# A change to a kernel

A Trainium2 kernel in raw Bass. Each change is traced through the code before it is run; then its result is given, and at the end why.

## The inputs

From the reference program:

~~~python
D_MODEL = 1024
BATCH = 1
SEQ = 512
DEPTH = 1
DEC_BATCH = 8
DEC_SEQ = 8
PAST_LEN = 4096
PAGE_SIZE = 128
CHUNK = 128
A_GROUPS = 4
A_WIDTH = 1024
A_GDIM = A_WIDTH // A_GROUPS
DN_HEADS = 8
DN_KDIM = 128
DN_VDIM = 128
DN_QK = DN_HEADS * DN_KDIM
DN_V = DN_HEADS * DN_VDIM
DN_CONV_CH = 2 * DN_QK + DN_V
CONV_W = 4
DN_CHUNK = 64
N_GROUPS = 4
EXP_PER_GROUP = 8
N_EXPERTS = N_GROUPS * EXP_PER_GROUP
TOP_K = 2
D_EXPERT = 256
N_MOD = 6
EPS = 1e-6
IN_SIZES = (A_WIDTH, A_WIDTH, DN_CONV_CH, DN_V, DN_HEADS, DN_HEADS, D_MODEL, D_MODEL)
IN_WIDTH = A_WIDTH * 2 + DN_CONV_CH + DN_V + DN_HEADS * 2 + D_MODEL * 2
kernel_name = 'hybrid_gmlp_gdn_hmoe_step'
~~~

The reference program's inputs, by name, type and shape:

~~~text
x_prompt: float32 [1, 512, 1024]
x_sample: float32 [8, 8, 1024]
c_prompt: float32 [1, 1024]
c_sample: float32 [8, 1024]
state_conv: float32 [1, 8, 3, 3072]
state_delta: float32 [1, 8, 8, 128, 128]
w_ada: float32 [1, 1024, 6144]
b_ada: float32 [1, 6144]
norm1: float32 [1, 1024]
norm2: float32 [1, 1024]
w_in: float32 [1, 1024, 8208]
conv_w: float32 [1, 4, 3072]
a_log: float32 [1, 8]
dt_bias: float32 [1, 8]
dn_norm: float32 [1, 128]
ln_v_w: float32 [1, 1024]
ln_v_b: float32 [1, 1024]
w_s: float32 [1, 4, 128, 128]
b_s: float32 [1, 4, 128]
w_pa: float32 [1, 1024, 1024]
w_pb: float32 [1, 1024, 1024]
w_o: float32 [1, 1024, 1024]
w_rg: float32 [1, 1024, 4]
b_rg: float32 [1, 4]
w_re: float32 [1, 1024, 32]
b_re: float32 [1, 32]
w_e_gate: float32 [1, 4, 8, 1024, 256]
w_e_up: float32 [1, 4, 8, 1024, 256]
w_e_down: float32 [1, 4, 8, 256, 1024]
final_norm: float32 [1024]
~~~

## The kernel

This version passes the check below. Parts that the changes do not touch are left out, as marked.

~~~python
import math
import numpy as np
import concourse.bass as bass
from concourse import mybir
from contextlib import ExitStack, contextmanager
F32 = mybir.dt.float32
BF16 = mybir.dt.bfloat16
I32 = mybir.dt.int32
U32 = mybir.dt.uint32
U16 = mybir.dt.uint16
ALU = mybir.AluOpType
ACT = mybir.ActivationFunctionType
AX = mybir.AxisListType
D = 1024
KC = D // 128
SEQ = 512
NB, NS = 8, 8
TOK = SEQ + NB * NS
HALF = TOK // 2
NT = 5
ROWS = [128] * 4 + [NB * NS]
# ... lines 22 to 24 left out
GW = 512
# ... lines 26 to 29 left out
def tile_cols(t):
    return slice(128 * t, 128 * t + ROWS[t])
def load_ada_half(sp, w_ada, i, h, to, arrived):
    for b in range(2):
        col = D * b + 512 * h
        sp.dma_start(to.rearrange("p (c b n) -> p c b n", c=4, b=2)[:, :, b],
                     w_ada[512 * i:512 * i + 512, col:col + 512].rearrange("(c p) n -> p c n", p=128)).then_inc(arrived, 16)
class Stream:
    def __init__(self, nc, ctx, ins):
        self.ring = ctx.enter_context(nc.sbuf_tensor("w_ring", [128, 2, KC, GW], F32))
# ... lines 40 to 42 left out
        def add(name, w, col, width=GW):
            self.at[name] = len(self.src)
            self.src.append((w[:, col:col + width].rearrange("(c p) n -> p c n", p=128), width))
        for name, col, n in (("zv", 1024, 2), ("zu", 0, 2)):
            for j in range(n):
                add(f"{name}{j}", w_in, col + GW * j)
        for j in (2, 3, 0, 1, 4, 5):
            add(f"qkv{j}", w_in, 2048 + GW * j)
        for j in range(2):
            add(f"zz{j}", w_in, 5120 + GW * j)
        for gate, col, w in (("ga", 6160, ins["w_pa"][0]), ("gb", 7184, ins["w_pb"][0])):
            for j in range(2):
                add(f"{gate}{j}", w_in, col + GW * j)
                add(f"{gate}p{j}", w, GW * j)
        add("o0", ins["w_o"][0], 0)
    def load(self, sp, n, free=None):
# ... lines 59 to 75 left out
    def sem(name):
        mine.append(nc.alloc_semaphore(name=name))
        return mine[-1]
# ... lines 79 to 92 left out
def build_ident(nc, m, step):
    g = nc.gpsimd
    step(g.memset(m.ident[:, :], 0.0))
    step(g.affine_select(out=m.ident[:, :], in_=m.ident[:, :], compare_op=ALU.not_equal, fill=1.0, base=0, pattern=[[-1, 128]],
# ... lines 97 to 99 left out
def build_constants(nc, m, step):
    g = nc.gpsimd
    def keep(ap, pattern, base, mult, op=ALU.is_ge, fill=0.0):
        step(g.affine_select(out=ap, in_=ap, compare_op=op, fill=fill, base=base, pattern=pattern,
# ... lines 104 to 116 left out
def phase_front(nc, m, ins, outs, st, psum):
    with ExitStack() as ctx:
        sb = lambda name, shape, dt=F32: ctx.enter_context(nc.sbuf_tensor(name, shape, dt))
        sem = ctx.enter_context(semaphores(nc))
        wada = sb("w_ada_slots", [128, 2, KC, GW])
        c9 = sb("c9", [9, D])
        cT = sb("cT", [128, KC, 32])
        bada = sb("bada", [128, 12, 128])
        mod = sb("mod", [128, 12, 128])
# ... lines 126 to 131 left out
        xt = sb("xt", [128, NT, D])
        T = nc.alloc_sbuf_tensor_at("zu_T", [128, 4, 4, HALF], F32, offset=xt_at)
        sq = sb("x_sq", [128, D])
        ss = sb("x_ss", [128, NT])
        rs = sb("x_rs", [128, NT])
        vn = sb("vn", [128, NT, D])
        lnw, lnb = sb("lnw", [128, D]), sb("lnb", [128, D])
# ... lines 139 to 145 left out
        rstd = sb("v_rstd", [128, NT])
# ... lines 147 to 149 left out
        S = nc.alloc_sbuf_tensor_at("zu_S", [128, 2, 4, 128], F32, offset=srow_at)
# ... lines 151 to 155 left out
        s1, xsq, xrs, xsc, xtr, xev = sem("pT_done"), sem("x_squared"), sem("x_rstd"), sem("x_scaled"), sem("x_tr"), sem("x_ev")
# ... lines 157 to 166 left out
        early, late = slice(0, HALF), slice(HALF, TOK)
# ... lines 168 to 173 left out
        def load_ada(sp, j):
            sp.dma_start(wada[:, j % 2], w_ada[:, GW * j:GW * j + GW].rearrange("(c p) n -> p c n", p=128)).then_inc(aslot[j % 2], 16)
        with nc.Block() as block:
            @block.sync
            def _(sp):
# ... lines 179 to 198 left out
                for q in range(4):
                    sp.dma_start(m.mod_dram.rearrange("r (j q c) -> q r j c", q=4, c=128)[q][:, 4:12],
                                 mod[32 * q:32 * q + 9, 4:12]).then_inc(modst, 16)
# ... lines 202 to 204 left out
            def _(pool):
# ... lines 206 to 213 left out
                g.memset(ss[:, :], 1.0).then_inc(init, 1)
# ... lines 215 to 217 left out
                for t in range(NT):
                    pool.wait_ge(xsq, t + 1)
                    q = rs[:, t:t + 1]
                    g.tensor_scalar(q, ss[:, t:t + 1], 1.0 / D, EPS, ALU.mult, ALU.add).then_inc(xstep, 1)
# ... lines 222 to 225 left out
                g.tensor_scalar(rstd[:, :], mv[:, :, 1], EPS, None, ALU.add).then_inc(rsd, 1)
                pool.wait_ge(rsd, 1)
                g.tensor_tensor(rstd[:, :], rstd[:, :], m.half[:, 0:NT], ALU.pow).then_inc(rsd, 1)
# ... lines 229 to 237 left out
            def _(act):
# ... lines 239 to 241 left out
                for t in range(4):
                    act.dma_start(xt[:, t, :], ins["x_prompt"][0, tile_cols(t), :]).then_inc(xloaded[t], 16)
                act.dma_start(xt[0:64, 4, :], ins["x_sample"].rearrange("b s d -> (b s) d")).then_inc(xloaded[4], 16)
# ... lines 245 to 250 left out
                for t in range(NT):
                    act.wait_ge(xloaded[t], 16)
                    if t:
                        act.wait_ge(xsq, t)
                    a.activation(sq[0:ROWS[t], :], xt[0:ROWS[t], t, :], ACT.Square, accum_out=ss[0:ROWS[t], t:t + 1]).then_inc(xsq, 1)
                    if t == 0:
                        act.wait_ge(init, 2)
                        for q in range(4):
                            act.dma_start(bada[32 * q:32 * q + 9, 0:4].rearrange("p (h k) c -> p h (k c)", h=2),
                                          ins["b_ada"][0, D * (q // 2):D * (q // 2) + D].rearrange("(h x n) -> x h n", h=2, x=2)[q % 2].partition_broadcast(9)).then_inc(bloaded, 16)
# ... lines 261 to 271 left out
                for i, (j, t) in enumerate(ZV_ORDER):
                    act.wait_ge(vmm, i + 1)
                    a.activation(vn[0:ROWS[t], t, GW * j:GW * j + GW], psum[zv_rows(j, t), zv_bank(i), :], ACT.Gelu).then_inc(vev, 1)
# ... lines 275 to 289 left out
                for i in range(PAIRS):
                    c = PLAIN + 2 * i
                    act.wait_ge(zmm, 7 * i + 1)
                    a.copy(m.aT[:, c, early], zu_bank(i, 0)).then_inc(p1d, 1)
# ... lines 294 to 297 left out
            def _(pe):
# ... lines 299 to 312 left out
                def mod_transposes(h):
                    pe.wait_ge(adaev, 2 * h + 2)
                    for k in (2 * h, 2 * h + 1):
                        last = te.transpose(psum[:, 6, 128 * k:128 * k + 128], mod[:, k, :], m.ident[:, :])
# ... lines 317 to 349 left out
                def zv_half(t, h):
                    if t == 2 and h == 0:
                        pe.wait_ge(xev, 5)
                    for c in range(4 * h, 4 * h + 4):
                        if t == 0:
                            pe.wait_ge(hod if c % 2 else hev, c // 2 + 1)
                        last = te.matmul(psum[:, zv_bank(t), :], m.hT[:, c, tile_cols(t)], zv0[:, c, :], start=c == 0, stop=c == KC - 1)
# ... lines 357 to 368 left out
                for i, (j, t) in enumerate(ZV_ORDER):
# ... lines 370 to 373 left out
                    elif i == 5:
# ... lines 375 to 377 left out
                        for c in range(KC):
                            for k, w in enumerate((zv0, zv1)):
                                last = te.matmul(psum[zv_rows(k, 4), k, :], m.hT[:, c, tile_cols(4)], w[:, c, :],
                                                 start=c == 0, stop=c == KC - 1, tile_position=(0, 64 * k))
                        last.then_inc(vmm, 2)
                    else:
                        pe.wait_ge(vev, i - 1)
                        for c in range(KC):
                            last = te.matmul(psum[:, zv_bank(i), :], m.hT[:, c, tile_cols(t)], zv1[:, c, :], start=c == 0, stop=c == KC - 1)
# ... lines 387 to 440 left out
                for c in range(KC):
# ... lines 442 to 444 left out
                    for t in range(4):
                        te.matmul(psum[:, c % 2, tile_cols(t)], vn[:, t, cs], wmT[:, c // 2, :], start=True, stop=True)
                    te.matmul(psum[:, 6 + c % 2, 0:64], vn[0:64, 4, cs], wmTn[:, c // 2, :], start=True, stop=True).then_inc(smm, 1)
            @block.vector
            def _(dve):
# ... lines 450 to 453 left out
                def add_bias(j):
                    bank = (4 if j < 9 else 6) + j % 2
                    dve.wait_ge(adamm, j + 1)
                    v.tensor_tensor(mod[:, j, :], psum[:, bank, 0:128], bada[:, j, :], ALU.add).then_inc(adaev, 1)
# ... lines 458 to 460 left out
                def keep_x(t):
                    dve.wait_ge(xtr, t + 1)
                    b = 2 + 2 * (t % 2)
                    v.tensor_copy(m.hT[:, :, tile_cols(t)].rearrange("p (a c) t -> p a c t", a=2),
# ... lines 465 to 479 left out
                def modulate(h):
                    ks, cs = slice(2 * h, 2 * h + 2), slice(4 * h, 4 * h + 4)
                    dve.wait_ge(adamm, 2 * h + 2)
                    v.tensor_tensor(mod[:, ks, :].rearrange("p m c -> p (m c)"), psum[:, 7, 256 * h:256 * h + 256],
# ... lines 484 to 536 left out
                def pair_sums(i):
                    c = PLAIN + 2 * i
                    a0, a1, b0, b1 = m.aT[:, c, early], m.aT[:, c, late], m.aT[:, c + 1, early], m.aT[:, c + 1, late]
# ... lines 540 to 567 left out
                for t in range(NT):
                    r = ROWS[t]
                    dve.wait_ge(vev, 7 + t if t < 4 else 6)
                    for j in range(2):
                        last = v.bn_stats(stats[0:r, t, j, :], vn[0:r, t, GW * j:GW * j + GW])
# ... lines 573 to 582 left out
                for t in range(NT):
                    r = ROWS[t]
                    v.tensor_scalar(vn[0:r, t, :], vn[0:r, t, :], mv[0:r, t, 0:1], rstd[0:r, t:t + 1],
# ... lines 586 to 625 left out
def phase_mid(nc, m, ins, outs, st, psum):
    with ExitStack() as ctx:
        sem = ctx.enter_context(semaphores(nc))
        two = lambda name: [sem(f"{name}_{g}") for g in range(2)]
        base, zz_base = m.mid_base, m.zz_base
        def at(name, shape, offset, dt=F32, start=None):
            return nc.alloc_sbuf_tensor_at(name, shape, dt, offset=(base if start is None else start) + offset)
# ... lines 633 to 712 left out
        qT = lambda t, hh: qkvT[:, hh, tile_cols(t)]
        kT = lambda t, hh: qkvT[:, H + hh, tile_cols(t)]
        vT = lambda t, hh: qkvT[:, 2 * H + hh, tile_cols(t)]
# ... lines 716 to 720 left out
        on_of = lambda t, g: qkvT[0:ROWS[t], hs(g), tile_cols(t)] if t < NEW else qkvT[0:64, hs(g), 0:128]
# ... lines 722 to 752 left out
        with nc.Block() as block:
# ... lines 754 to 818 left out
            def _(pool):
                p = nc.gpsimd
                p.memset(wba[:, :, :], 0.0).then_inc(init, 1)
                p.memset(m.ss[:, :, :], 1.0).then_inc(init, 1)
# ... lines 823 to 827 left out
                for q in range(4):
                    p.affine_select(out=sel[:, :], in_=sel[:, :], compare_op=ALU.not_equal, fill=1.0, base=-32 * q, pattern=[[-1, 16]],
# ... lines 830 to 839 left out
                def gates():
                    pool.wait_ge(qsq, 8)
                    pool.wait_ge(aprep, 8)
                    sk = m.ss[:, :, H:2 * H]
# ... lines 844 to 852 left out
                def scales():
                    pool.wait_ge(qsq, 16)
                    step(p.tensor_scalar(rr[:, :, H:2 * H], m.ss[:, :, 0:H], EPS, None, ALU.add))
# ... lines 856 to 907 left out
            def _(act):
# ... lines 909 to 922 left out
                def square(n):
# ... lines 924 to 926 left out
                    for t in range(4):
                        cs = slice(128 * t, 128 * t + 128)
                        a.activation(sqb[:, cs], psum[:, 4, cs], ACT.Square, accum_out=m.ss[:, t, CH[n]:CH[n] + 1])
                    a.activation(sqn[:, :], psum[0:64, 5, 0:128], ACT.Square, accum_out=m.ss[0:64, 4, CH[n]:CH[n] + 1]).then_inc(qsq, 1)
# ... lines 931 to 1081 left out
                def square_o(t):
                    for g in G2:
# ... lines 1084 to 1086 left out
                        a.activation(sq_of(t)[0:ROWS[t], hs(g)], on_of(t, g), ACT.Square).then_inc(sqd[g], 1)
# ... lines 1088 to 1113 left out
            def _(pe):
                te = nc.tensor
                def qk_transposes(n):
# ... lines 1117 to 1119 left out
                    for t in range(NT):
                        last = te.transpose(psum[0:ROWS[t], 4 + t // 4, 128 * (t % 4):128 * (t % 4) + 128], qkvT[:, CH[n], tile_cols(t)], m.ident[:, :])
# ... lines 1122 to 1135 left out
                def between(n):
# ... lines 1137 to 1144 left out
                    if n == 2:
                        pe.wait_ge(baev, 1)
                        pe.wait_ge(init, 10)
                        for t in range(NT):
                            last = te.matmul(psum[0:ROWS[t], 6, 16 * t:16 * t + 16], baT[:, tile_cols(t)], sel[:, :], start=True, stop=True)
# ... lines 1150 to 1436 left out
            def _(dve):
# ... lines 1438 to 1611 left out
                def gate(t):
                    rows = ROWS[t]
                    for g in G2:
                        dve.wait_ge(otr[g], t + 1)
                        z = zzT[:, hs(g), tile_cols(t)]
# ... lines 1617 to 1697 left out
ORDER = (0, 4, 1, 2, 3)
POS = {t: p for p, t in enumerate(ORDER)}
PROWS = [ROWS[t] for t in ORDER]
EARLY_POS = 3
# ... lines 1702 to 1708 left out
class Region:
    def __init__(self, nc, offset):
        self.nc, self.offset = nc, offset
    def __call__(self, name, shape, dt=F32):
        x = self.nc.alloc_sbuf_tensor_at(name, shape, dt, offset=self.offset)
        size = 2 if dt == BF16 else 4
        for n in shape[1:]:
            size *= n
        self.offset += -(-size // 32) * 32
        return x
def expert_memory(nc, m):
    ring = m.ring_base
    weights = lambda name, offset: nc.alloc_sbuf_tensor_at(name, [128, 2, 2, KC, DE], F32, offset=offset)
    rows = lambda name, offset: nc.alloc_sbuf_tensor_at(name, [128, 2, 2, D], F32, offset=offset)
    m.spare = (ring + 49152, ring + 83968)
    base = m.merge_base = m.q_base
    m.gu = [weights("w_gate_up0", ring + 51200), weights("w_gate_up1", ring + 16384),
            weights("w_gate_up2", base)]
    m.wd = [rows("w_down0", base + 32768), rows("w_down1", ring), rows("w_down2", base + 103616), rows("w_down3", base + 87232)]
    m.kept_rows = base
    m.y_base, m.gu_base = ring, ring + 51200
# ... lines 1730 to 1737 stand in the diff
        self.gmax, self.gsum, self.gx = small("gmax", [128, NT]), small("gsum", [128, NT]), small("gx", [128, NT, NG])
        self.gone, self.pen, self.mx = small("gone", [128, NT, NG]), small("pen", [128, NT, NG]), small("mx", [128, NT])
        self.mv, self.both = small("mv", [128, 2, NT]), small("both", [128, NT, NE], BF16)
        self.v = small("slot_value", [128, 2, NT])
        assert small.offset <= m.spare[0] + 2048
        self.em = Region(nc, m.spare[1] + 4096)("em", [128, NT, NE])
        keep = Region(nc, m.merge_base + 49152)
# ... lines 1745 to 1757 stand in the diff
        self.split = sem("r_parts")
        self.table_done, self.weight_logits = sem("table_done"), sem("r_weight_logits")
        self.n = 0
        self.strict, self.onesb, self.odd = m.rcb[:, 0:128], m.rcb[:, 128:256], m.rcb[:, 276:308]
        self.low = m.rcb[:, 256:266].rearrange("p (k t) -> p k t", k=2)
        self.high = m.rcb[:, 266:276].rearrange("p (k t) -> p k t", k=2)
def choose_experts(nc, dve, m, r, lo, hi, part):
    v = nc.vector
    n = hi - lo
    at = slice(lo, hi)
    def step(i):
        r.n += 1
        i.then_inc(r.step, 1)
        dve.wait_ge(r.step, r.n)
    bc = lambda x, k: x.unsqueeze(2).broadcast_to([128, n, k])
    tt = lambda out, a, b, op: step(v.tensor_tensor(out, a, b, op))
    glog, elog = m.logits[:, at, 0:NG], m.logits[:, at, NG:36].rearrange("p t (g e) -> p t g e", g=NG)
    gmax, gone, pen, mx, em = r.gmax[:, at], r.gone[:, at, :], r.pen[:, at, :], r.mx[:, at], r.em[:, at, :]
    def first_of(out, k):
        tt(out, out, m.rc[:, 0:k].unsqueeze(1).broadcast_to([128, n, k]), ALU.mult)
        step(v.tensor_reduce(mx, out, AX.X, ALU.max))
# ... lines 1779 to 1801 left out
    for x, part in enumerate((r.high, r.low)):
        for k in range(2):
            last = v.tensor_tensor(r.parts[:, x, k, at, :], r.onehot_step[:, k, at, :],
                                   part[:, k, at].unsqueeze(2).broadcast_to([128, hi - lo, NE // 2]), ALU.mult)
def slot_rows_of(nc, dve, m, r, lo, hi, counts):
    v = nc.vector
    at, n = slice(lo, hi), hi - lo
    def step(i):
        r.n += 1
        i.then_inc(r.step, 1)
        dve.wait_ge(r.step, r.n)
    dve.wait_ge(r.counted, 1 if lo == 0 else 2)
    for k in range(2):
        i = v.tensor_tensor(r.prod[:, k, at, :], r.one[:, k, at, :], counts.rearrange("p (t e) -> p t e", e=NE), ALU.mult)
        if k:
            step(i)
    for k in range(2):
        i = v.tensor_reduce(r.v[:, k, at], r.prod[:, k, at, :], AX.X, ALU.add)
        if k:
            step(i)
    for k in range(2):
# ... lines 1823 to 1828 stand in the diff
    sg = sb(18432, "gate_sig", [128, 4, TOK])
    tmp = sb(27648, "pair_sums", [128, 2, 4, HALF])
    Taz = m.Taz
    m.ints = sb(50688, "ints", [128, 128], I32)
    ss, rstd = sb(96256, "x2_ss", [128, NT + 1]), sb(96288, "x2_rstd", [128, NT])
    wr = Region(nc, m.spare[0])("w_router", [128, KC, 36])
    S = sb(51200, "S_weights", [128, 2, 3, 4, 128])
    Th = sb(63488, "T_h", [128, 3, 4, HALF])
    wo1 = sb(63488, "w_o_second", [128, KC, GW])
    modp = sb(79872, "mod_prompt", [128, 3, D])
    n2 = sb(92160, "norm2b", [128, D])
    junk = sb(18432, "x2_sq_out", [128, D], BF16)
    xs = sb(20480, "x2_step", [128, 2, GW])
    h2 = sb(24576, "h2", [128, 2, D])
    modn = sb(51200, "mod_new", [128, 3, D])
    h2T = Region(nc, m.spare[1])("h2T", [128, KC, 128])
    xld, mld, nld, rld = sem("x2_loaded"), sem("mod_loaded"), sem("mod_new_loaded"), sem("router_loaded")
    gev, mev, init = sem("gate_ev"), sem("m_ev"), sem("m_init")
    prod, win, sd, td, hd = sem("pair_mm"), sem("pair_sum"), sem("S_done"), sem("T_done"), sem("T_h_done")
    p1d = sem("p1_kept")
    omm, oev, x2d, sc2 = sem("o_mm"), sem("o_ev"), sem("x2_done"), sem("sc2_done")
    xsq, rsd, hsc, h2d, h2tr, h2ev, h2st = (sem(n) for n in ("x2_sq", "x2_rs", "h2_scaled", "h2_done", "h2_tr", "h2T_done", "h2_stored0"))
    h2st = [h2st, sem("h2_stored1")]
# ... lines 1852 to 1857 stand in the diff
    first = st.at["ga0"]
    mod = lambda p: modn if ORDER[p] == 4 else modp
    PAIRS = 14
    tile_of = lambda i: i // 2 + 1
    gate = lambda i: tile_of(i) % 2 == 0
    gev_after = lambda i: 4 + 2 * sum(gate(k) for k in range(i + 1))
    mev_after = lambda i: sum((0 if gate(k) else 2 if tile_of(k) < 4 else 4) for k in range(i + 1))
    mixer = lambda q: m.aT if q < 4 else m.zzT
    half = token_half
# ... lines 1867 to 1872 stand in the diff
                sp.dma_start(wo1[:, :, :], ins["w_o"][0][:, GW:].rearrange("(c p) n -> p c n", p=128)).then_inc(o1ld, 16)
        sp.wait_ge(prod, 7 * PAIRS)
        load_gate_up(sp, m, ins, 0, (0, 1))
        sp.wait_ge(win, 7 * PAIRS)
        sp.wait_ge(mev, mev_after(PAIRS - 1))
        load_down(sp, m, ins, 0, (0, 1))
# ... lines 1879 to 1897 stand in the diff
        p.memset(m.logits[:, :, :], 0.0).then_inc(init, 1)
        n = [0]
        def step(i):
            n[0] += 1
            i.then_inc(rconst, 1)
            pool.wait_ge(rconst, n[0])
        route_constants(nc, m, step)
        pool.wait_ge(prod, 84)
        pool.dma_start(wr[:, :, 0:NG], ins["w_rg"][0].rearrange("(c p) n -> p c n", p=128)).then_inc(rld, 16)
        pool.dma_start(wr[:, :, NG:36], ins["w_re"][0].rearrange("(c p) n -> p c n", p=128)).then_inc(rld, 16)
        pool.dma_start(m.rbias[:, 0:NG], ins["b_rg"][0].partition_broadcast(128)).then_inc(rld, 16)
        pool.dma_start(m.rbias[:, NG:36], ins["b_re"][0].partition_broadcast(128)).then_inc(rld, 16)
        pool.wait_ge(prod, 7 * PAIRS)
        p.memset(r.ones[:, :], 1.0).then_inc(init, 1)
        for t in range(NT):
            pool.wait_ge(xsq, t + 1)
            q = rstd[:, t:t + 1]
            p.tensor_scalar(q, ss[:, t:t + 1], 1.0 / D, EPS, ALU.mult, ALU.add).then_inc(rsd, 1)
            pool.wait_ge(rsd, 2 * t + 1)
            if t == END:
                pool.wait_ge(xsq, NT + 1)
                p.tensor_scalar(q, ss[:, NT:NT + 1], 1.0 / D, q, ALU.mult, ALU.add).then_inc(rsd, 1)
                pool.wait_ge(rsd, 2 * t + 2)
# ... lines 1921 to 1929 stand in the diff
        w0 = st.ring[:, first % 2]
        for n in range(4):
            a.activation(sg[:, n, :].rearrange("p (a t) -> p a t", a=6), w0[:, 0:6, 128 * n:128 * n + 96], ACT.Sigmoid).then_inc(gev, 1)
        for i in range(PAIRS):
            j, u = i % 2, tmp[:, i % 2]
            act.wait_ge(prod, 7 * i + 1)
            if i >= 2:
                act.wait_ge(win, 7 * (i - 1))
                act.wait_ge(gev, gev_after(i - 2))
                act.wait_ge(mev, mev_after(i - 2))
            a.copy(u[:, 0, :], psum[:, 7 * i % 8, 0:HALF]).then_inc(p1d, 1)
            if not gate(i):
                continue
            act.wait_ge(mev, mev_after(i))
            act.wait_ge(win, 7 * i + 6)
            a.activation(sg[:, j, :].rearrange("p (a t) -> p a t", a=2), u[:, 0:2, :], ACT.Sigmoid).then_inc(gev, 1)
            act.wait_ge(win, 7 * i + 7)
            a.activation(sg[:, j + 2, :].rearrange("p (a t) -> p a t", a=2), u[:, 2:4, :], ACT.Sigmoid).then_inc(gev, 1)
        act.wait_ge(prod, 7 * PAIRS)
        for b in range(NB):
            act.dma_start(modn[NS * b:NS * b + NS], m.mod_dram[1 + b, 2 * D:5 * D].partition_broadcast(NS)).then_inc(nld, 16)
            act.dma_start(modn[64 + NS * b:64 + NS * b + NS, 0, :], m.mod_dram[1 + b, 2 * D:3 * D].partition_broadcast(NS)).then_inc(nld, 16)
        act.wait_ge(mev, mev_after(PAIRS - 1))
        act.wait_ge(init, 3)
        act.wait_ge(mld, 32)
        act.wait_ge(win, 7 * PAIRS)
        a.copy(h2[64:65, 1, :], modp[64:65, 1, :]).then_inc(shd, 1)
        def square(p):
            rows = PROWS[p]
# ... lines 1959 to 1970 stand in the diff
        def keep_h2T(p):
            rows = PROWS[p] + (PROWS[p] == 64)
            act.wait_ge(h2tr, p + 1)
            if p:
                act.wait_ge(lmm, p)
            a.copy(h2T[:, :, 0:rows].rearrange("p (a c) t -> p a c t", a=2),
                   psum[:, 4:6, :].rearrange("p a (c t) -> p a c t", t=128)[:, :, :, 0:rows]).then_inc(h2ev, 1)
        def keep_half(j):
            act.wait_ge(x4tr, j + 1)
            act.wait_ge(lmm, END)
            a.copy(h2T[:, 4 * j:4 * j + 4, :].rearrange("p c t -> p (c t)"), psum[:, 4 + j, :]).then_inc(h2ev, 1)
        square(0)
        for p in range(1, END):
            store_h2(p - 1)
            keep_h2T(p - 1)
            square(p)
        store_h2(END - 1)
        keep_h2T(END - 1)
# ... lines 1989 to 1995 stand in the diff
        te = nc.tensor
        def product(i, k, w, x):
            n = 7 * i + k
            if n >= 8 and (n - 8) % 7 == 0:
                pe.wait_ge(p1d, (n - 8) // 7 + 1)
            elif n >= 8:
                pe.wait_ge(win, 7 * ((n - 8) // 7) + (0, 2, 1, 5, 4, 6, 7)[(n - 8) % 7])
            for c in range(4):
                last = te.matmul(psum[:, n % 8, 0:HALF], w[:, c, :], x[:, c, :], start=c == 0, stop=c == 3)
            last.then_inc(prod, 1)
        for i in range(PAIRS):
            q, j = tile_of(i), i % 2
            if j == 0:
                w = st.wait(pe, first + q)
            X = m.hT if gate(i) else mixer(q)
            T = Th if gate(i) else Taz
            product(i, 0, w[:, 0:4, n0(j)], half(X, 0, 0))
            product(i, 1, w[:, 4:8, n0(j)], half(X, 1, 0))
            pe.wait_ge(sd, 4 * i + 4)
            if gate(i):
                pe.wait_ge(hd, 4)
# ... lines 2017 to 2027 left out
        def o_half(p, j, cs):
            tile, i = ORDER[p], 2 * p + j
            if i >= 4 and cs[0] == 0:
                pe.wait_ge(oev, i - 3)
            for c in cs:
                last = te.matmul(psum[:, i % 4, :], mT[:, c, tile_cols(tile)], wo[j][:, c, :], start=c == 0, stop=c == KC - 1)
            if cs[-1] == KC - 1:
                last.then_inc(omm, 1)
        def o_new(p):
            for c in range(KC):
                for j in range(2):
                    last = te.matmul(psum[64 * j:64 * j + 64, (2 * p + j) % 4, :], mT[:, c, tile_cols(4)], wo[j][:, c, :],
                                     start=c == 0, stop=c == KC - 1, tile_position=(0, 64 * j))
            last.then_inc(omm, 2)
        def h2_transposes(p):
            rows = PROWS[p] + (PROWS[p] == 64)
            pe.wait_ge(h2d, p + 1)
# ... lines 2045 to 2048 left out
            for c in range(KC):
                last = te.transpose(psum[:, 4 + c // 4, 128 * (c % 4):128 * (c % 4) + rows],
                                    h2[0:rows, p % 2, 128 * c:128 * c + 128], m.ident[0:rows, 0:rows])
            last.then_inc(h2tr, 1)
        def last_transposes(j):
            pe.wait_ge(xwd, j + 1)
            pe.wait_ge(h2ev, END)
            for c in range(4):
                last = te.transpose(psum[:, 4 + j, 128 * c:128 * c + 128], h2[:, END % 2, GW * j + 128 * c:GW * j + 128 * c + 128], m.ident[:, :])
            last.then_inc(x4tr, 1)
        def logits(p, cs=range(KC)):
            rows = PROWS[p] + (PROWS[p] == 64)
            pe.wait_ge(h2ev, p + 1 + cs[0] // 4)
            pe.wait_ge(rld, 64)
            if p >= 2:
                pe.wait_ge(ld, p - 1)
# ... lines 2065 to 2068 left out
        def constant_logits():
            pe.wait_ge(ld, 2)
# ... lines 2071 to 2094 left out
        def table(lo, hi):
            pe.wait_ge(r.hot, 1 if lo == 0 else 2)
            for p in range(lo, hi):
                rows = PROWS[p]
                for k in range(2):
                    for x in range(2):
                        last = te.matmul(psum[:, 2, 128:144], r.onehot_slot[0:rows, k, p, :], r.parts[0:rows, x, k, p, :],
                                         start=p == k == x == 0, stop=p == END and k == x == 1)
# ... lines 2103 to 2112 left out
        for p in range(2, NT):
# ... lines 2114 to 2120 left out
            if p == END:
# ... lines 2122 to 2124 left out
        logits(END, range(0, 4))
        table(0, EARLY_POS)
        last_transposes(1)
        logits(END, range(4, KC))
        late_counts()
        table(EARLY_POS, NT)
    def vector(dve):
# ... lines 2132 to 2180 left out
            c = 4 * (q // 2 % 2) + j
            if not gate(i):
                dve.wait_ge(gev, gev_after(i - 2) if i >= 2 else 4)
                dve.wait_ge(win, 7 * i + 6)
                v.tensor_tensor(t3(out(j)), u[:, 0:2, :], t3(sg[:, j, :]), ALU.mult).then_inc(mev, 1)
                k += 1
                if q > 4:
                    dve.wait_ge(mev, k)
                    v.tensor_tensor(mT[:, c, :], mT[:, c, :], sg[:, j, :], ALU.add).then_inc(mev, 1)
                    k += 1
            dve.wait_ge(prod, 7 * i + 7)
            dve.wait_ge(win, 7 * i + 5)
            v.tensor_tensor(u[:, 2, :], u[:, 2, :], p(6), ALU.add).then_inc(win, 1)
            if not gate(i):
                dve.wait_ge(win, 7 * i + 7)
                v.tensor_tensor(t3(out(j + 2)), u[:, 2:4, :], t3(sg[:, j + 2, :]), ALU.mult).then_inc(mev, 1)
                k += 1
                if q > 4:
                    dve.wait_ge(mev, k)
                    v.tensor_tensor(mT[:, c + 2, :], mT[:, c + 2, :], sg[:, j + 2, :], ALU.add).then_inc(mev, 1)
                    k += 1
# ... lines 2202 to 2220 stand in the diff
            dve.wait_ge(rsd, 2 * p + 2)
            if p >= 2:
# ... lines 2223 to 2229 stand in the diff
            cols = slice(GW * j, GW * j + GW)
            if j == 0:
# ... lines 2232 to 2238 stand in the diff
        dve.wait_ge(nld, 32 * NB)
        v.scalar_tensor_tensor(modn[0:64, 2, :], modn[0:64, 2, :], 1.0, n2[0:64, :], ALU.add, ALU.mult).then_inc(sc2, 1)
        dve.wait_ge(sc2, 2)
        residual(1, 0)
        residual(1, 1)
        add_logits(0)
        second_norm(1)
        residual(2, 0)
        add_logits(1)
        residual(2, 1)
        second_norm(2)
        residual(3, 0)
        dve.wait_ge(cmm, 1)
        v.tensor_copy(r.const[:, :], psum[:, 7, 64:100]).then_inc(cd, 1)
        add_logits(2)
        residual(3, 1)
        dve.wait_ge(ld, 3)
        choose_experts(nc, dve, m, r, 0, EARLY_POS, 0)
        second_norm(3)
        choose_experts(nc, dve, m, r, 0, EARLY_POS, 1)
        residual(END, 0)
        scaled(0)
        split_pairs(nc, dve, m, r, 0, EARLY_POS)
        add_logits(3)
        slot_rows_of(nc, dve, m, r, 0, EARLY_POS, psum[:, 2, 0:96])
        residual(END, 1)
        scaled(1)
        dve.wait_ge(rsd, 2 * END + 3)
        dve.wait_ge(x4tr, 2)
        h = h2[:, END % 2, :]
        v.scalar_tensor_tensor(h, h, rstd[:, END:], modp[:, 1, :], ALU.mult, ALU.add).then_inc(h2d, 1)
        dve.wait_ge(lmm, NT)
        dve.wait_ge(cd, 1)
        v.scalar_tensor_tensor(m.logits[:, END, :], psum[:, 6 + END % 2, 0:36], rstd[:, END:], r.const[:, :], ALU.mult, ALU.add).then_inc(ld, 1)
        dve.wait_ge(ld, NT)
        choose_experts(nc, dve, m, r, EARLY_POS, NT, 0)
        choose_experts(nc, dve, m, r, EARLY_POS, NT, 1)
        split_pairs(nc, dve, m, r, EARLY_POS, NT)
        slot_rows_of(nc, dve, m, r, EARLY_POS, NT, psum[:, 3, 0:64])
# ... lines 2278 to 2284 left out
    return dict(sync=sync, gpsimd=gpsimd, scalar=scalar, tensor=tensor, vector=vector)
def route_constants(nc, m, step):
    p = nc.gpsimd
    ints = m.ints
    step(p.iota(ints[:, 0:128], pattern=[[1, 128]], base=0, channel_multiplier=0))
# ... lines 2290 to 2293 left out
    step(p.affine_select(out=m.rcb[:, 0:128], in_=m.rcb[:, 0:128], compare_op=ALU.is_gt, fill=0.0, base=0,
                         pattern=[[1, 128]], channel_multiplier=-1))
    step(p.iota(ints[:, 0:10], pattern=[[-1, 2], [0, NT]], base=256, channel_multiplier=-2))
    step(p.tensor_copy(m.rcb[:, 256:266], ints[:, 0:10]))
    step(p.iota(ints[:, 0:10], pattern=[[0, 2], [-256, NT]], base=2304, channel_multiplier=0))
    step(p.tensor_copy(m.rcb[:, 266:276], ints[:, 0:10]))
    high = m.rcb[:, 266:276].rearrange("p (k t) -> p k t", k=2)
    for q in range(2):
        step(p.memset(high[:, :, q], 256.0 * (8 - ORDER[q])))
# ... lines 2303 to 2307 left out
def expert_programs(nc, m, ins, psum, sem):
    sb = Region(nc, m.merge_base + 49152)
    ac = sb("act", [128, 2, DE])
    sb = Region(nc, m.merge_base + 51200)
    xg = sb("x_gathered", [128, 2, D])
    xT, aT = sb("xT", [128, 2, KC, 128]), sb("actT", [128, 2, 2, 128])
    m.y_last = Region(nc, m.spare[1])("y_last", [128, D])
    wide = Region(nc, sb.offset)
    slot_rows, ovc = wide("slot_rows", [128, 2 * NT, 128]), wide("ovc", [128, OVER_BLOCKS, NE])
    yo = sb("y_block", [128, 2, D])
    assert wide.offset <= sb.offset
    sg = Region(nc, m.spare[0])("silu_gate", [128, 2, DE])
# ... lines 2320 to 2332 left out
    h2d, h2tr, h2st, ld = (m.merged[n] for n in ("h2d", "h2tr", "h2st", "ld"))
# ... lines 2334 to 2339 left out
    assert sb.offset <= m.merge_base + 87232
# ... lines 2341 to 2348 left out
    def all_steps(eng, run, after=lambda hi: None):
        run(0, FIXED)
        eng.wait_ge(overd, 1)
        n = eng.value_load(m.over[0:1, OVER_BLOCKS:OVER_BLOCKS + 1], min_val=0, max_val=OVER_BLOCKS)
        with eng.If(n > 0):
            run(FIXED, STEPS)
            after(STEPS)
            eng.nop()
        with eng.Else():
            after(FIXED)
            eng.nop()
    def sync(sp):
        sp.wait_ge(gth[0], 16)
        load_gate_up_of(sp, m, ins, 2, 1, 5)
        load_down_of(sp, m, ins, 3, 0, 6)
# ... lines 2364 to 2369 left out
            return tuple(sp.value_load(m.over[0:1, at + u:at + u + 1], min_val=0, max_val=NE - 1) for u in range(1 if pair == LONE else 2))
        def run(lo, hi):
            for s in range(lo - WD_BUFS if lo else 0, hi):
                g, d = s + GU_BUFS, s + WD_BUFS
                if g == GU_BUFS:
                    sp.wait_ge(first_half_used, 1)
                    load_gate_up_half(sp, m, ins, g, experts(g), 0)
                    sp.wait_ge(gmm, s + 1)
                    load_gate_up_half(sp, m, ins, g, experts(g), 1)
                elif max(lo, GU_BUFS) <= g < hi:
                    sp.wait_ge(gmm, s + 1)
                    load_gate_up(sp, m, ins, g, experts(g))
                if s == 1:
                    sp.wait_ge(constd, 1)
                    load_down_of(sp, m, ins, 3, 1, 7)
                if max(lo, WD_BUFS) <= d < hi:
                    sp.wait_ge(dmm, s + 1)
                    load_down(sp, m, ins, d, experts(d))
            sp.wait_ge(gmm, hi if lo else hi - 2)
        all_steps(sp, run)
    def gpsimd(pool):
# ... lines 2391 to 2396 stand in the diff
                pool.wait_ge(xtr, s - 1)
            p.indirect_dma_start(out=xg[:, s % 2, :], out_offset=None, in_=m.h2_dram[:, :],
                                 in_offset=bass.IndirectOffsetOnAxis(ap=m.toks[:, block_pair(s):block_pair(s) + 1], axis=0),
                                 bounds_check=last_tok, oob_is_err=False).then_inc(gth[s % 2], 16)
        def scatter(s):
            pool.wait_ge(yev, s + 1)
            p.indirect_dma_start(out=m.y_dram[:, :], out_offset=bass.IndirectOffsetOnAxis(ap=m.pairs[:, block_pair(s):block_pair(s) + 1], axis=0),
                                 in_=yo[:, s % 2, :], in_offset=None,
                                 bounds_check=last_pair, oob_is_err=False).then_inc(sct[s % 2], 16)
        def run(lo, hi):
            pool.wait_ge(r.table_done, 2)
            gather(lo)
            gather(lo + 1)
            if lo == 0:
                p.memset(m.y_last[:, :], 0.0).then_inc(ps, 1)
                pool.wait_ge(ps, 1)
                c = block_pair(LAST)
                p.indirect_dma_start(out=m.y_dram[:, :], out_offset=bass.IndirectOffsetOnAxis(ap=m.pairs[:, c:c + 1], axis=0),
                                     in_=m.y_last[:, :], in_offset=None,
                                     bounds_check=last_pair, oob_is_err=False).then_inc(zeroed, 16)
            for s in range(lo, hi):
# ... lines 2418 to 2452 left out
    def tensor(pe):
# ... lines 2454 to 2498 left out
        def over_tables():
            pe.wait_ge(over_hot, 1)
            for i in range(2 * NT):
                n = PROWS[i % NT]
# ... lines 2503 to 2619 left out
    return dict(sync=sync, gpsimd=gpsimd, scalar=scalar, tensor=tensor, vector=vector)
# ... lines 2621 to 2648 left out
def load_down_of(sp, m, ins, s, u, e):
    w = ins["w_e_down"][0].rearrange("g e (p c) d -> (g e) p c d", p=128)
    sp.dma_start(m.wd[s % WD_BUFS][:, u], w[e]).then_inc(m.wd_loaded[s % WD_BUFS], 16)
def load_down(sp, m, ins, s, experts):
    parts = 2 // len(experts)
    for u, e in enumerate(experts):
        w = ins["w_e_down"][0].rearrange("g e (p c) d -> (g e) p c d", p=128)
        for h in range(parts):
            cs = slice(2 // parts * h, 2 // parts * (h + 1))
            sp.dma_start(m.wd[s % WD_BUFS][:, u, cs], w[e][:, cs]).then_inc(m.wd_loaded[s % WD_BUFS], 16)
def final_programs(nc, m, ins, outs, psum, sem):
    sb = Region(nc, m.kept_rows)
    x2 = sb("x2_again", [128, NT, D])
    gp, gn, fn = sb("g2_prompt", [128, D]), sb("g2_new", [64, D]), sb("final_norm_b", [128, D])
    y = [Region(nc, m.gu_base + 8192 * t if t < 4 else m.y_base)(f"y_pairs{t}", [128, 2, D]) for t in range(NT)]
    sb = Region(nc, m.merge_base + 103616)
    diag = sb("diag_weight", [128, NT, 2, 128])
    yg = sb("y_gated", [128, 2, D])
    sb = Region(nc, m.merge_base + 87232)
    sq, y_last_g = sb("fin_sq", [128, D]), sb("y_last_gated", [128, D])
    EARLY = 2
    ss, rs = m.fin_ss, sb("fin_rs", [128, NT])
# ... lines 2671 to 2675 left out
    x = lambda t: x2[0:ROWS[t], t, :]
    out = lambda t: y[t][0:ROWS[t], 0, :]
    banks = lambda t: slice(2 * (0, 1, 3, 2, 0)[t], 2 * (0, 1, 3, 2, 0)[t] + 2)
    def sync(sp):
        def load_x(t, to):
            sp.dma_start(x2[0:ROWS[t], t, :], m.x2_dram[tile_cols(t), :]).then_inc(to, 16)
# ... lines 2682 to 2684 left out
        sp.dma_start(gp[:, :], m.mod_dram[0, 5 * D:].partition_broadcast(128)).then_inc(gpld, 16)
        for t in range(EARLY):
            load_x(t, x2ld)
        for b in range(NB):
            sp.dma_start(gn[NS * b:NS * b + NS], m.mod_dram[1 + b, 5 * D:].partition_broadcast(NS)).then_inc(g2ld, 16)
# ... lines 2690 to 2692 left out
        load_x(2, x2late[2 - EARLY])
        sp.dma_start(fn[:, :], ins["final_norm"].partition_broadcast(128)).then_inc(g2ld, 16)
        load_y(3)
        load_x(3, x2late[3 - EARLY])
        load_y(4)
        load_x(4, x2late[4 - EARLY])
        for t in range(NT):
            sp.wait_ge(fo, t + 1)
            dst = outs["y_prompt"][0, tile_cols(t), :] if t < 4 else outs["y_sample"].rearrange("b s d -> (b s) d")
            sp.dma_start(dst, out(t)).then_inc(m.y_stored, 16)
        sp.wait_ge(m.y_stored, 16 * NT)
    def gpsimd(pool):
        p = nc.gpsimd
        for t in range(NT):
            q = rs[:, t:t + 1]
            pool.wait_ge(fq, t + 1)
            p.tensor_scalar(q, ss[:, t:t + 1], 1.0 / D, EPS, ALU.mult, ALU.add).then_inc(fr, 1)
            pool.wait_ge(fr, 2 * t + 1)
            p.tensor_tensor(q, q, m.half[:, 0:1], ALU.pow).then_inc(fr, 1)
    def scalar(act):
# ... lines 2713 to 2717 left out
        for t in range(NT):
# ... lines 2719 to 2721 left out
            a.activation(sq[0:ROWS[t], :], x(t), ACT.Square, accum_out=ss[0:ROWS[t], t:t + 1]).then_inc(fq, 1)
    def tensor(pe):
        te = nc.tensor
        pe.wait_ge(dg, 1)
        for t in range(NT):
            r = ROWS[t]
            if t < EARLY:
                pe.wait_ge(lg, 1)
                for hf in range(2):
                    last = te.matmul(psum[:, banks(t).start + hf, :], m.rows_of[:, tile_cols(t)], y_last_g[:, 512 * hf:512 * hf + 512],
# ... lines 2732 to 2742 left out
            for hf in range(2):
                last = te.matmul(acc[:, hf, :], m.rows_of[:, tile_cols(t)], m.y_last[:, 512 * hf:512 * hf + 512], start=False, stop=True)
            last.then_inc(ysum, 1)
    def vector(dve):
# ... lines 2747 to 2758 left out
        def early(t):
# ... lines 2760 to 2767 left out
        for t in range(NT):
            r = ROWS[t]
            if t < EARLY:
                early(t)
# ... lines 2772 to 2785 left out
    return dict(sync=sync, gpsimd=gpsimd, scalar=scalar, tensor=tensor, vector=vector)
def phase_tail(nc, m, ins, outs, st, psum):
    with ExitStack() as ctx:
        sem = ctx.enter_context(semaphores(nc))
# ... lines 2790 to 2811 left out
def program(nc, ins, outs):
    ctx = ExitStack()
    with ctx:
        m = Mem()
        sb = lambda name, shape, dt=F32: ctx.enter_context(nc.sbuf_tensor(name, shape, dt))
        m.mod_dram = nc.dram_tensor("mod_scratch", (9, 6 * D), F32, kind="Internal").ap()
        m.h2_dram, m.x2_dram = (nc.dram_tensor(n, (TOK, D), F32, kind="Internal").ap() for n in ("h2_scratch", "x2_scratch"))
# ... lines 2819 to 2821 left out
        m.y_dram = nc.dram_tensor("pair_scratch", (2 * TOK, D), F32, kind="Internal").ap()
# ... lines 2823 to 2832 left out
        with ExitStack() as mixers:
# ... lines 2834 to 2844 left out
            m.ss = msb("ss_qk", [128, NT, 16])
# ... lines 2846 to 2854 left out
_OUTS = [("y_prompt", (1, SEQ, D)), ("y_sample", (NB, NS, D)), ("conv_prompt", (1, 1, HIST, 3 * D)),
         ("conv_sample", (1, NB, HIST, 3 * D)), ("delta_prompt", (1, 1, H, 128, 128)),
         ("delta_sample", (1, NB, H, 128, 128)), ("chunk_v_sample", (1, NB, NS, D))]
# ... lines 2858 to 2862 left out
    ins = {name: nc.dram_tensor(name, a.shape, mybir.dt.from_np(a.dtype), kind="ExternalInput").ap()
           for name, a in arrays.items()}
# ... lines 2865 to 2868 left out
~~~

## The check

Each version is built for the chip and then run in the instruction-level simulator with its race detector on. The run must end, and the outputs must be finite and agree with the reference within bounds. A version can fail by a data race, a semaphore race, a deadlock, NaN or inf, wrong values, a read of memory that it has not written, or a refusal by the build. The simulator fills memory that was never written with NaN and refuses most reads of bytes that still belong to an earlier tile.

## Change 1, to the kernel above

~~~diff
--- before.py
+++ after.py
@@ -1730,8 +1730,9 @@
     tail = Region(nc, base + 96448)
     m.iota, m.rc, m.rcb = tail("iota", [128, 128]), tail("route_const", [128, ROUTE_CONST]), tail("route_const_bf", [128, 312], BF16)
     m.slots = tail("slot_numbers", [128, 128])
-    assert tail.offset <= base + 99520
-    m.x2 = Region(nc, base + 99520)("x2", [128, NT, D])
+    m.routing_tail = tail.offset
+    early, late = Region(nc, base + 99520), Region(nc, base + 51200)
+    m.x2 = [(early if p < EARLY_POS else late)(f"x2_{p}", [128, D]) for p in range(NT)]
 class Routing:
     def __init__(self, nc, m, sem):
         small = Region(nc, m.spare[0] + 1152)
@@ -1745,13 +1746,14 @@
         self.ones, self.const = keep("ones_row", [128, 128]), keep("logit_const", [128, 36])
         self.one = keep("one", [128, 2, NT, NE])
         assert keep.offset <= m.merge_base + 51200
-        work = Region(nc, m.merge_base + 51200)
+        work = Region(nc, m.merge_base + 59392)
         self.prod = work("prod", [128, 2, NT, NE])
         self.onehot_slot = work("onehot_slot", [128, 2, NT, 128], BF16)
+        assert work.offset <= m.merge_base + 63488
+        work = Region(nc, m.routing_tail)
         self.parts = work("pair_parts", [128, 2, 2, NT, NE // 2], BF16)
-        assert work.offset <= m.merge_base + 59392
-        work = Region(nc, m.merge_base + 59392)
         self.onehot_step = work("onehot_step", [128, 2, NT, NE // 2], BF16)
+        assert work.offset <= m.merge_base + 99520
         self.count = Region(nc, m.spare[1] + 4096)("count_u", [128, NE], U32)
         self.step, self.chosen, self.counted, self.hot, self.tabled = (sem(n) for n in (
             "r_dve", "r_chosen", "r_counted", "r_onehot", "r_tabled"))
@@ -1823,6 +1825,10 @@
         for p in range(lo, hi):
             last = v.tensor_scalar(r.onehot_slot[:, k, p, :], m.slots[:, :], r.v[:, k, p:p + 1], None, ALU.is_equal)
     last.then_inc(r.hot, 1)
+def load_x(eng, ins, m, p):
+    if ORDER[p] == 4:
+        return eng.dma_start(m.x2[p][0:64, :], ins["x_sample"].rearrange("b s d -> (b s) d"))
+    return eng.dma_start(m.x2[p][:, :], ins["x_prompt"][0, tile_cols(ORDER[p]), :])
 def merge_programs(nc, m, ins, st, psum, sem):
     sb = lambda offset, name, shape, dt=F32: Region(nc, m.merge_base + offset)(name, shape, dt)
     mT = sb(0, "mT", [128, KC, TOK])
@@ -1852,6 +1858,7 @@
     lmm, ld, o1ld, rconst = sem("logit_mm"), sem("logit_done"), sem("w_o_second_loaded"), sem("route_consts")
     x2st = sem("x2_stored")
     m.merged = dict(h2d=h2d, h2tr=h2tr, h2st=h2st, ld=ld, x2st=x2st)
+    xlate = [sem(f"x2_loaded{p}") for p in range(EARLY_POS, NT)]
     xwd, x4tr, shd, cmm, cd = sem("last_tile_scaled"), sem("last_tile_tr"), sem("shift_row"), sem("const_mm"), sem("const_done")
     r = m.routing = Routing(nc, m, sem)
     END = NT - 1
@@ -1867,6 +1874,7 @@
     n0, n1 = (lambda j: slice(128 * j, 128 * j + 128)), (lambda j: slice(256 + 128 * j, 384 + 128 * j))
     def sync(sp):
         st.load(sp, first + 2, (gev, 4))
+        load_down_of(sp, m, ins, 2, 1, 5)
         for q in range(1, 7):
             st.load(sp, first + 2 + q, (prod, 14 * q))
             if q == 6:
@@ -1879,19 +1887,23 @@
         load_gate_up(sp, m, ins, 1, (2, 3))
         for p, t in enumerate(ORDER[:END]):
             sp.wait_ge(x2d, 2 * p + 2)
-            sp.dma_start(m.x2_dram[tile_cols(t), :], m.x2[0:ROWS[t], t, :]).then_inc(x2st, 16)
+            sp.dma_start(m.x2_dram[tile_cols(t), :], m.x2[p][0:ROWS[t], :]).then_inc(x2st, 16)
+            if p == 1:
+                sp.wait_ge(h2d, 2)
+                for late in range(EARLY_POS, NT):
+                    load_x(sp, ins, m, late).then_inc(xlate[late - EARLY_POS], 16)
+            if p == EARLY_POS - 1:
+                sp.wait_ge(h2d, EARLY_POS)
+                sp.wait_ge(x2st, 16 * EARLY_POS)
+                load_down_of(sp, m, ins, 2, 0, 4)
         sp.wait_ge(omm, 10)
-        load_down(sp, m, ins, 1, (2, 3))
         load_gate_up_of(sp, m, ins, 2, 0, 4)
-        sp.wait_ge(xwd, 2)
-        sp.wait_ge(xsq, NT + 1)
-        sp.wait_ge(x2st, 16 * NT)
-        load_down(sp, m, ins, 2, (4, 5))
         sp.wait_ge(h2d, NT)
         sp.wait_ge(h2tr, END)
         sp.wait_ge(x4tr, 2)
         sp.wait_ge(h2st[0], 48)
         sp.wait_ge(h2st[1], 32)
+        load_down(sp, m, ins, 1, (2, 3))
     def gpsimd(pool):
         p = nc.gpsimd
         p.memset(ss[:, :], 1.0).then_inc(init, 1)
@@ -1921,9 +1933,8 @@
             p.tensor_tensor(q, q, m.half[:, 0:1], ALU.pow).then_inc(rsd, 1)
     def scalar(act):
         a = nc.scalar
-        for t in range(4):
-            act.dma_start(m.x2[:, t, :], ins["x_prompt"][0, tile_cols(t), :]).then_inc(xld, 16)
-        act.dma_start(m.x2[0:64, 4, :], ins["x_sample"].rearrange("b s d -> (b s) d")).then_inc(xld, 16)
+        for p in range(EARLY_POS):
+            load_x(act, ins, m, p).then_inc(xld, 16)
         act.wait_ge(m.delta0_late, 32)
         act.dma_start(modp[:, :, :], m.mod_dram[0, 2 * D:5 * D].partition_broadcast(128)).then_inc(mld, 16)
         act.dma_start(n2[:, :], ins["norm2"][0].partition_broadcast(128)).then_inc(mld, 16)
@@ -1959,12 +1970,12 @@
             act.wait_ge(x2d, 2 * p + 2)
             if p:
                 act.wait_ge(xsq, p)
-            a.activation(junk[0:rows, :], m.x2[0:rows, ORDER[p], :], ACT.Square, accum_out=ss[0:rows, p:p + 1]).then_inc(xsq, 1)
+            a.activation(junk[0:rows, :], m.x2[p][0:rows, :], ACT.Square, accum_out=ss[0:rows, p:p + 1]).then_inc(xsq, 1)
         def square_half(j):
             cols = slice(GW * j, GW * j + GW)
             act.wait_ge(x2d, 2 * END + j + 1)
             act.wait_ge(xsq, END + j)
-            a.activation(junk[:, cols], m.x2[:, ORDER[END], cols], ACT.Square, accum_out=ss[:, END + j:END + j + 1]).then_inc(xsq, 1)
+            a.activation(junk[:, cols], m.x2[END][:, cols], ACT.Square, accum_out=ss[:, END + j:END + j + 1]).then_inc(xsq, 1)
         def store_h2(p):
             act.wait_ge(h2d, p + 1)
             act.dma_start(m.h2_dram[tile_cols(ORDER[p]), :], h2[0:PROWS[p], p % 2, :]).then_inc(h2st[p % 2], 16)
@@ -1989,7 +2000,7 @@
         square_half(0)
         keep_half(0)
         square_half(1)
-        act.dma_start(m.x2_dram[tile_cols(ORDER[END]), :], m.x2[:, ORDER[END], :]).then_inc(x2st, 16)
+        act.dma_start(m.x2_dram[tile_cols(ORDER[END]), :], m.x2[END][:, :]).then_inc(x2st, 16)
         keep_half(1)
         store_h2(END)
     def tensor(pe):
@@ -2202,19 +2213,21 @@
         dve.wait_ge(mld, 32)
         v.scalar_tensor_tensor(modp[:, 2, :], modp[:, 2, :], 1.0, n2[:, :], ALU.add, ALU.mult).then_inc(sc2, 1)
         dve.wait_ge(sc2, 1)
-        dve.wait_ge(xld, 80)
+        dve.wait_ge(xld, 16 * EARLY_POS)
         dve.wait_ge(init, 2)
         def add_logits(p):
             rows = PROWS[p] + (PROWS[p] == 64)
             dve.wait_ge(lmm, p + 1)
             v.tensor_tensor(m.logits[0:rows, p, :], psum[0:rows, 6 + p % 2, 0:36], m.rbias[0:rows, :], ALU.add).then_inc(ld, 1)
         def residual(p, j):
-            i, tile, rows = 2 * p + j, ORDER[p], PROWS[p]
+            i, rows = 2 * p + j, PROWS[p]
             dve.wait_ge(omm, i + 1)
+            if p >= EARLY_POS and j == 0:
+                dve.wait_ge(xlate[p - EARLY_POS], 16)
             part = slice(0, 128) if rows == 128 else slice(64 * j, 64 * j + 64)
             v.tensor_tensor(xs[0:rows, j, :], psum[part, i % 4, :], mod(p)[part, 0, GW * j:GW * j + GW], ALU.mult).then_inc(oev, 1)
             dve.wait_ge(oev, i + 1)
-            x = m.x2[0:rows, tile, GW * j:GW * j + GW]
+            x = m.x2[p][0:rows, GW * j:GW * j + GW]
             v.tensor_tensor(x, x, xs[0:rows, j, :], ALU.add).then_inc(x2d, 1)
         def second_norm(p):
             rows = PROWS[p]
@@ -2223,7 +2236,7 @@
                 dve.wait_ge(h2tr, p - 1)
                 dve.wait_ge(h2st[p % 2], 16 * (p // 2))
             h = h2[0:rows, p % 2, :]
-            v.scalar_tensor_tensor(h, m.x2[0:rows, ORDER[p], :], rstd[0:rows, p:p + 1], mod(p)[0:rows, 2, :], ALU.mult, ALU.mult).then_inc(hsc, 1)
+            v.scalar_tensor_tensor(h, m.x2[p][0:rows, :], rstd[0:rows, p:p + 1], mod(p)[0:rows, 2, :], ALU.mult, ALU.mult).then_inc(hsc, 1)
             dve.wait_ge(hsc, p + 1)
             v.tensor_tensor(h, h, mod(p)[0:rows, 1, :], ALU.add).then_inc(h2d, 1)
         def scaled(j):
@@ -2232,7 +2245,7 @@
                 dve.wait_ge(h2tr, END - 1)
                 dve.wait_ge(h2st[END % 2], 16 * (END // 2))
             dve.wait_ge(x2d, 2 * END + j + 1)
-            v.tensor_tensor(h2[:, END % 2, cols], m.x2[:, ORDER[END], cols], modp[:, 2, cols], ALU.mult).then_inc(xwd, 1)
+            v.tensor_tensor(h2[:, END % 2, cols], m.x2[END][:, cols], modp[:, 2, cols], ALU.mult).then_inc(xwd, 1)
         residual(0, 0)
         residual(0, 1)
         second_norm(0)
@@ -2391,6 +2404,7 @@
         p = nc.gpsimd
         pool.wait_ge(h2st[0], 48)
         pool.wait_ge(h2st[1], 32)
+        pool.wait_ge(m.merged["x2st"], 16 * NT)
         last_tok, last_pair = p.to_reg(TOK - 1), p.to_reg(2 * TOK - 1)
         def gather(s):
             if s >= 2:
~~~

### Trace

1. Hunks in order.
- Memory: `m.x2` becomes five tiles, early p0–p2 from base+99520 and late p3–p4 from base+51200; `routing_tail` is recorded.
- Routing: `prod` and `onehot_slot` move to base+59392; `parts` and `onehot_step` move to `routing_tail`, with new asserts.
- `load_x` is a new helper, and `xlate` gives one semaphore per late tile.
- Sync: expert 5's down rows load early into slot 2; x2 stores use position indices; p==1 loads the late tiles; p==2 waits `h2d` 3 and `x2st` 48, then loads expert 4's down rows; `load_down(1)` moves to the end; waits on `xwd`, `xsq` and `x2st` 80 go.
- Scalar: only p0–p2 load, on `xld`; squares and the last store are re-indexed.
- Vector: `xld` wait falls to 48; `xlate` waits enter `residual`; re-indexing.
- Pool, experts: a wait for `x2st` 80.

2. Addresses, relative to base. Each x2 tile is 4096 B. p0 is 99520–103616, p1 to 107712, p2 to 111808; p3 is 51200–55296, p4 to 59392. `wd[2]` is 103616–120000, so u=0 covers exactly p1 and p2, and u=1 is 111808–120000.
`prod` is 2·5·32·4 = 1280 B and `onehot_slot` is 2560 B, so they end at 63232, under the asserted 63488.

3. Does the tail assert hold? Fixed parts are 512 + 640 + 512 = 1664 B, plus `parts` 640 and `onehot_step` 320. From 96448 to 99520 there are 3072 B, leaving 448 B for `ROUTE_CONST`, that is 112 floats. Its value is not printed; nothing printed shows it larger. No verdict can rest on it.

4. Does the early load of u=1 hit a live tenant? Those bytes held x2 tiles 3 and 4, filled by the scalar queue at its first lines with no wait. No printed merge buffer now sits there: the early tiles end at 111808. `wd_loaded[2]` still gets 16 + 16, the total of the old `load_down(sp, m, ins, 2, (4, 5))`.

5. Do the late loads overwrite `modn` (51200–63488) while it is read? Sync waits `x2d` 4 and `h2d` 2. The second `h2d` comes from `second_norm(1)`, whose add reads `mod(1)[0:rows, 1, :]`; it follows `hsc`, and the residual products are covered by `oev` and `x2d`. ORDER[1] is 4, so p1 is the only user of `modn`. `S`, at the same place, was finished before `modn` was loaded. No conflict.

6. Who fills x2 before each read? For p0–p2, `xld` receives 3·16 = 48, and the vector waits 48. For p3, `residual(3, 0)` waits `xlate[0]`; for p4, `xlate[1]`. Sync issues both after p1's store. `second_norm(1)` does not need them, so there is no cycle. Row counts: only p1 has 64 rows, and `load_x` writes `[0:64]` there.

7. Are the moved routing buffers safe? `prod` and `onehot_slot` lie in `modn[:, 2]`, last read in `second_norm(1)`, while `slot_rows_of` runs after `scaled(0)`. Later `xT` uses these bytes, after a gather, which waits `table_done` 2. `parts` lies in `wd[3]` u=1 (95424–103616), loaded after `constd`; the setter of `constd` is left out, but the old tail constants were in the same slot. `table` consumes `parts` before the gathers.

8. Does the gather overwrite late x2? `xg` is 51200–59392. Pool waits `h2st` 48 and 32, which imply `h2d` 5, hence squares, `scaled` and norms of p3 and p4 are done. The stores' reads are covered by `x2st` 80: four from sync, one from scalar. Closed by `pool.wait_ge(m.merged["x2st"], 16 * NT)`.

9. Removed sync waits. Sync later waits `gth[0]` 16, which follows pool's `x2st` 80, so the final `load_x` from `x2_dram` remains ordered. `junk` and `h2` reuse by gate/up u=1 follows `h2d` NT and the h2 stores. `load_down(1)` moving later only delays its data; the ring bytes are already free.

10. Does `sp.wait_ge(x2st, 16 * EARLY_POS)` prove that stores 0, 1 and 2 have landed? The increments are p0, p1, p2 from sync, p3 from sync after this wait, and p4 from scalar: `act.dma_start(m.x2_dram[...ORDER[END]...]...).then_inc(x2st, 16)`. p3 is after the wait in program order. Is p4?

11. What p4's store needs: `square_half(1)` waits `x2d` 10, and `keep_half(0)` waits `x4tr` 1 and `lmm` 4. `x2d` 10 needs `omm` 10 and `xlate[1]`. Sync issues the `xlate[1]` load at p==1, before p2's store is issued. From there the vector runs `residual(2, …)`, `second_norm(2)`, `residual(3, …)`, `second_norm(3)`, `residual(4, …)` on `omm`, `rsd`, `h2tr`, `h2st` and `ld`; none of the printed waits names anything that sync does after p==1. Some tensor lines between are left out, but the printed ones wait only on vector, scalar and pool.

12. So p4's 16 is not ordered after sync's wait for 48. If store 2 (or part of it) is late, p0 + p1 + p4 = 48 meets the wait. The Trainium skill's DMA page says that completions are not FIFO and warns of DMAs in flight sharing one semaphore, where a later one's increments fill the earlier one's count. The two queues here are separate. The old code waited only for the full 80 on `x2st`, so the ambiguity is new.

13. Consequence: sync then issues `load_down_of(sp, m, ins, 2, 0, 4)` into 103616–111808, the bytes of x2 tiles 1 and 2, with their stores not proven complete. On an ordinary schedule p4 comes many microseconds later, so values would come out right; the fault is in the semaphore's ordering. The other reads of p1 and p2 are closed: `h2d` 3 follows both squares through `rsd`.

14. Weighing. Buffers, counts and the pool wait are consistent, and no cycle or unwritten read appears. The one open fault is the partial wait on `x2st` with an unordered increment from the scalar queue. A detector that asks whether other increments can meet the wait should report it; one following only the simulated order would let it pass. The forecast is a semaphore race at that wait, with a pass the main alternative.

Verdict before the run: it fails with a semaphore race (chance of passing: 36 in 100).

### Result

The version failed with a semaphore race.

~~~text
SemaphoreRace: Activation (I-6787) increments semaphore 146:x2_stored from 64 to 80 and is not ordered after SP (I-5683)'s wait for it >= 48, which can be met by SP (I-5680) (incremented it to 48) and also by this update: on hardware the wait may pass after either.
~~~

## Trying a fix

Step 10 asks about this fault and step 12 finds it: I-6787 is scalar's store of p4, taking `x2_stored` from 64 to 80; I-5683 is sync's wait for 48, normally met by I-5680. Scalar must wait for 64, whose fourth store sync issues after that wait; the total of 80 stays.

~~~diff
--- before.py
+++ after.py
@@ -2001,4 +2001,5 @@
         keep_half(0)
         square_half(1)
+        act.wait_ge(x2st, 16 * END)
         act.dma_start(m.x2_dram[tile_cols(ORDER[END]), :], m.x2[END][:, :]).then_inc(x2st, 16)
         keep_half(1)
~~~

Before p4's store only sync's four stores raise `x2st`, so scalar's 64 needs all of them, and the fourth is issued after sync's wait for 48. p4's increment is then ordered after that wait. Sync's fourth store needs `x2d` 8 and `h2d` 3, neither of which follows p4's store, so no cycle is visible. Later waits for 80 keep their count. The remaining risk is a second fault at a left-out line, such as the tensor queue's waits on `wd_loaded`. Chance of passing: 84 in 100.

The patched version passed the check.

The run confirms that scalar's wait for 64 orders the last increment and that the patched version does not deadlock; no run was made on a chip. It cures the fault, as the fourth increment can only come after sync has passed 48. Scalar's last store, and `keep_half(1)` queued behind it, can no longer overlap the landing of sync's stores. The forecast's doubt about `wd_loaded` guessed at left-out lines, and the pass shows no such fault. The try's "must wait for 64" is stricter than the rule. A wait for 48 on the scalar queue would also do, since store 3 is issued after sync's wait and so only stores 0, 1 and 2 can first bring the count to 48; p4's increment would then be ordered after the increments that sync's wait counted.

## Why change 1 failed

The rule is that an increment which a wait for at least a count did not count, but which could help to meet it in place of one that it counted, must be ordered after the wait, or after the increments that the wait counted; the store of position 4 was ordered after neither. It comes from the message and from how a wait for at least a count works.

Before the change, the printed wait on `x2st` asked for 80, the whole total, so no sum of other stores could meet it early.

On a chip, an early pass would let expert 4's rows overwrite x2 tiles 1 and 2 while a store may still read them. A long chain of compute precedes store 4, so whether a chip would hit it is unclear (not run).

The trace in hindsight. The forecast was right, by the right cause. The deciding steps, 10, 11 and 12, hold. Recounted: 103616 to 111808 is x2 tiles 1 and 2, 63232 is the end of `onehot_slot`, and 448 B remain for `ROUTE_CONST`. Steps 3, 7 and 11 leaned on left-out lines (`ROUTE_CONST`, the setter of `constd`, tensor lines). Step 13's "many microseconds later" is an estimate; the message shows only that the store came last in that run. The patched version's pass settles the space and layout doubts for the simulator only.

To carry over. When a change adds a wait for part of a semaphore's total, list every increment of that semaphore on every queue, and check that each one beyond that count is ordered after the wait or after the increments that it counts.
